# A change to a kernel

A Trainium2 kernel in Tile. Each change is traced through the code before it is run; then its result is given, and at the end why.

## The inputs

From the reference program:

~~~python
D_MODEL = 1024
BATCH = 1
SEQ = 256
DEPTH = 2
DEC_BATCH = 1
DEC_SEQ = 512
PAST_LEN = 128
GRID_W = 64
ROPE_THETA = 10000.0
NORM_EPS = 1e-6
NEG_INF = -1e30
MLA_HEADS = 8
MLA_NOPE = 64
MLA_ROPE = 32
MLA_V = 64
MLA_DQK = MLA_NOPE + MLA_ROPE
MLA_Q_RANK = 384
MLA_KV_RANK = 256
MLA_QBLK = 128
MLA_WIDTH = MLA_HEADS * MLA_V
DIL_PAIRS = ((128, 1), (512, 4), (2048, 16))
DIL_GROUPS = 3
DIL_HPG = 4
DIL_HD = 64
DIL_HEADS = DIL_GROUPS * DIL_HPG
DIL_WIDTH = DIL_HPG * DIL_HD
NA_HEADS = 8
NA_HD = 64
NA_KH = 8
NA_KW = 16
NA_WIDTH = NA_HEADS * NA_HD
N_BRANCH = 3
IN_SIZES = (MLA_Q_RANK, MLA_KV_RANK, MLA_ROPE, MLA_WIDTH, 3 * DIL_HEADS * DIL_HD, DIL_WIDTH, 3 * NA_HEADS * NA_HD, NA_WIDTH, N_BRANCH * D_MODEL)
D_IN = 384 + 256 + 32 + 512 + 2304 + 256 + 1536 + 512 + 3072
kernel_name = 'hybrid_mla_dilated_natten_encoder'
_drawn_inputs = setup_inputs
def setup_inputs(seed: int = 0) -> dict:
    key = jax.random.key(seed)
    ks = jax.random.split(key, 18)
    f32 = jnp.float32
    nrm = lambda k, shape, sc: jax.random.normal(k, shape, f32) * sc
    return {
        'x_prompt': nrm(ks[0], (BATCH, SEQ, D_MODEL), 1.0),
        'x_sample': nrm(ks[1], (DEC_BATCH, DEC_SEQ, D_MODEL), 1.0),
        'c_prompt': nrm(ks[2], (BATCH, D_MODEL), 1.0),
        'c_sample': nrm(ks[3], (DEC_BATCH, D_MODEL), 1.0),
        'w_ada': nrm(ks[4], (DEPTH, D_MODEL, 3 * D_MODEL), 0.5 * D_MODEL ** -0.5),
        'b_ada': nrm(ks[5], (DEPTH, 3 * D_MODEL), 0.01),
        'g_pre': 1.0 + nrm(ks[6], (DEPTH, D_MODEL), 0.02),
        'g_post': 1.0 + nrm(ks[7], (DEPTH, D_MODEL), 0.02),
        'w_in': nrm(ks[8], (DEPTH, D_MODEL, D_IN), D_MODEL ** -0.5),
        'g_q': 1.0 + nrm(ks[9], (DEPTH, MLA_Q_RANK), 0.02),
        'w_uq': nrm(ks[10], (DEPTH, MLA_Q_RANK, MLA_HEADS * MLA_DQK), MLA_Q_RANK ** -0.5),
        'g_kv': 1.0 + nrm(ks[11], (DEPTH, MLA_KV_RANK), 0.02),
        'w_ukv': nrm(ks[12], (DEPTH, MLA_KV_RANK, MLA_HEADS * (MLA_NOPE + MLA_V)), MLA_KV_RANK ** -0.5),
        'rpb': nrm(ks[13], (DEPTH, NA_HEADS, 2 * NA_KH - 1, 2 * NA_KW - 1), 0.1),
        'w_pa': nrm(ks[14], (DEPTH, MLA_WIDTH, D_MODEL), MLA_WIDTH ** -0.5),
        'w_pb': nrm(ks[15], (DEPTH, DIL_WIDTH, D_MODEL), DIL_WIDTH ** -0.5),
        'w_pc': nrm(ks[16], (DEPTH, NA_WIDTH, D_MODEL), NA_WIDTH ** -0.5),
        'w_out': nrm(ks[17], (DEPTH, D_MODEL, D_MODEL), D_MODEL ** -0.5),
    }
def setup_inputs(seed=0):
    import zlib
    import numpy as np
    out = dict(_drawn_inputs(seed))
    spreads = {}
    factors = {'b_ada': 2.83, 'g_pre': 4.409, 'g_post': 6.316, 'g_q': 8.0, 'g_kv': 8.0, 'rpb': 3.418}
    for name, (base, spread) in spreads.items():
        noise = np.random.default_rng([zlib.crc32(name.encode()), seed]).standard_normal(out[name].shape)
        drawn = base * np.exp(spread * noise) if base else spread * noise
        out[name] = __import__('jax').numpy.asarray(drawn.astype(out[name].dtype))
    for name, factor in factors.items():
        out[name] = (out[name] * factor).astype(out[name].dtype)
    return out
~~~

## The kernel

This version passes the check below. Parts that the changes do not touch are left out, as marked.

~~~python
import math
from contextlib import ExitStack
import numpy as np
import concourse.bass as bass
import concourse.tile as tile
from concourse import bass_isa, mybir
from concourse._compat import with_exitstack
from concourse.masks import make_identity
F32 = mybir.dt.float32
F32R = mybir.dt.float32r
BF16 = mybir.dt.bfloat16
AF = mybir.ActivationFunctionType
ALU = mybir.AluOpType
AX = mybir.AxisListType
RED = bass_isa.ReduceOp
P = 128
D = 1024
KT = 8
NS, NP_ = 512, 256
T = NS + NP_
DEPTH = 2
EPS = 1e-6
NEG = -1e30
NFEAT = 60
NPZ = 1
PS = dict(mm=3, s=4, t=2, o=2)
HOLD = 6
NW = (0, 64, 192, 256)
EARLY = (1, 3, 2)
F_CQ, F_CKV, F_KR, F_GA, F_B, F_GB, F_C, F_GC, F_MG = 0, 3, 5, 6, 10, 22, 24, 32, 36
C_B, C_PRE, C_POST, C_GQ, C_GKV, NCOL = 0, 24, 32, 40, 43, 45
GROUPS = ((0, NS), (NS, NP_))
def psum(name):
    return dict(name=name, space=bass.MemoryType.PSUM)
@with_exitstack
def trunk_kernel(ctx, tc, x_t, c_row, c_col, w_ada0, w_ada, cols, w_feat, w_val, w_uqk, w_qr, w_uv, w_pj, w_o,
                 bias_s, bias_p, rope_t, mask_b, mask_c, y_t):
    nc = tc.nc
    depth = w_feat.shape[0]
    pool = ctx.enter_context(tc.tile_pool(name="main", bufs=1))
    dram = ctx.enter_context(tc.tile_pool(name="scratch", bufs=1, space=bass.MemoryType.DRAM))
    ps_mm = ctx.enter_context(tc.tile_pool(name="ps_mm", bufs=PS["mm"], space=bass.MemoryType.PSUM))
    ps_s = ctx.enter_context(tc.tile_pool(name="ps_s", bufs=PS["s"], space=bass.MemoryType.PSUM))
    ps_t = ctx.enter_context(tc.tile_pool(name="ps_t", bufs=PS["t"], space=bass.MemoryType.PSUM))
    ps_o = ctx.enter_context(tc.tile_pool(name="ps_o", bufs=PS["o"], space=bass.MemoryType.PSUM))
    BUFS = dict(tq=4, wo=3 * HOLD, cv=14, st=11, rp=4, go=4, f=1)
    BUFS.update()
    RINGS = dict(q=(4, 1024), wh=(4, NS), wl=(4, NS), s=(6, NS), wr=(3, 1024), z=(16, 4), z4=(3, 2 * KT))
    RINGS.update()
    SINGLE = dict(hm=2 * KT * T, pz=NPZ * 2 * NS, rope=2 * NS, ident=P, ones=P, mb=640, mc=512, col=depth * NCOL,
                  ada=depth * 48, gpost=depth * 16, ab=depth * KT * 4, eps=1)
    ROUNDED = ("hm", "pz", "q", "wh", "wl")
    def U(tag, dt=F32, name=None):
        return pool.tile([P, T], dt, tag=tag, name=name or tag, bufs=BUFS[tag])
    def TQ():
        return pool.tile([P, 1024], F32, tag="tq", name="tq", bufs=BUFS["tq"])
    sizes = dict(SINGLE, **{k: n * w for k, (n, w) in RINGS.items()})
    part = {}
    for dt, names in ((F32R, [k for k in sizes if k in ROUNDED]), (F32, [k for k in sizes if k not in ROUNDED])):
        total = -(-sum(sizes[k] for k in names) // 16) * 16
        fixed = pool.tile([P, total], dt, name=f"fixed{len(names)}", bufs=1)
        at = 0
        for k in names:
            part[k] = fixed[:, at:at + sizes[k]]
            at += sizes[k]
    def ring(name):
        n, width = RINGS[name]
        t = part[name]
        state = dict(i=0)
        def take():
            i = state["i"]
            state["i"] = (i + 1) % n
            return t[:, i * width:(i + 1) * width]
        return take
    Q, S, WR, WH, WL, Z, Z4_ = (ring(k) for k in ("q", "s", "wr", "wh", "wl", "z", "z4"))
    def SP(name="sp"):
        return ps_s.tile([P, NS], F32, tag="s", name=name)
    rope = part["rope"].rearrange("p (a n) -> p a n", a=2)
    def Z4(name):
        return Z4_().rearrange("p (k g) -> p k g", g=2)
    def f(ap):
        return ap.bitcast(F32)
    ident, ones, eps = part["ident"], part["ones"], part["eps"]
    make_identity(nc, ident)
    nc.vector.memset(ones, 1.0)
    mb, mc = part["mb"].bitcast(BF16), part["mc"].bitcast(BF16)
    col = part["col"].rearrange("p (l n) -> p l n", n=NCOL)
    ada = part["ada"].rearrange("p (l g n) -> p l g n", l=depth, g=2)
    gpost = part["gpost"].rearrange("p (l g n) -> p l g n", l=depth, g=2)
    ab_ = part["ab"].rearrange("p (l k a b) -> p l k a b", l=depth, k=KT, a=2)
    ab = [[ab_[:, l, k] for k in range(KT)] for l in range(depth)]
    pz_ = part["pz"]
    pz = [[pz_[:, (2 * i + j) * NS:(2 * i + j + 1) * NS] for j in range(2)] for i in range(NPZ)]
    th_scr = dram.tile([depth, 24, P, T], F32, name="th_scr")
    o_scr = dram.tile([depth, 10, P, T], F32, name="o_scr")
    y_scr = dram.tile([P, KT, T], F32, name="y_scr")
# ... lines 97 to 99 left out
    jobs = []
    def sub_lo(out, a, b, eng=None):
        if eng is None:
            state["lo"] += 1
            eng = nc.gpsimd if state["lo"] % 2 else nc.vector
        eng.tensor_sub(out, a, b)
    def load_split(src, n, keep=None):
        raw = WR()
        nc.sync.dma_start(out=raw[:, :n], in_=src)
        parts = []
        w = 384 if keep else 512
        for o in range(0, n, w):
            m = min(w, n - o)
            if keep:
                t = U(keep, F32R)
                hi, lo = t[:, :w], t[:, w:]
            else:
                hi, lo = WH(), WL()
            nc.scalar.copy(hi[:, :m], raw[:, o:o + m])
            sub_lo(lo[:, :m], raw[:, o:o + m], f(hi[:, :m]))
            parts.append((hi, lo))
        return w // P, parts
    def feat_mm(src, nk, act, name="mm", c0=0, parts=None, groups=(0, 1)):
        if parts is None:
            parts = load_split(src, nk * 128)
        outs = []
        for g in (0, 1):
            if g in groups:
                outs.append(ps_mm.tile([P, GROUPS[g][1]], F32, tag=f"g{g}", name=f"{name}{g}"))
            else:
                outs.append(None)
        for k in range(nk):
# ... lines 132 to 135 left out
            ah, al = act[k]
            for wi, (w, a) in enumerate(((hi, ah), (hi, al), (lo, ah))):
                for g in range(2):
                    if outs[g] is not None:
                        nc.tensor.matmul(outs[g], w[:, wsl], a[g],
                                         start=(k == 0 and wi == 0), stop=(k == nk - 1 and wi == 2))
        return outs
    def evac(outs, dst, fn):
        for g, (o, n) in enumerate(GROUPS):
            fn(dst[:, o:o + n], outs[g])
    def ones_sum(tiles, g, space, tag):
        tot = space.tile([P, GROUPS[g][1]], F32, tag=tag, name="tot")
        for i, x in enumerate(tiles):
            nc.tensor.matmul(tot, ones, x, start=(i == 0), stop=(i == len(tiles) - 1))
        return tot
    def rstd_of(items):
        for dst, ssum, n, t in items:
            nc.scalar.activation(t, ssum, AF.Ln, bias=eps[:, 0:1], scale=1.0 / n)
        for dst, ssum, n, t in items:
            nc.scalar.activation(dst, t, AF.Exp, scale=-0.5)
        for dst, ssum, n, t in items:
            v = U("rp", name="rv")[:, :dst.shape[-1]]
            nc.vector.tensor_scalar(v, ssum, 1.0 / n, EPS, ALU.mult, ALU.add)
            nc.scalar.activation(t, dst, AF.Square)
            nc.vector.scalar_tensor_tensor(t, t, -0.5, v, ALU.mult, ALU.mult)
            nc.vector.scalar_tensor_tensor(dst, t, 1.5, dst, ALU.add, ALU.mult)
    def add_square(acc, x, first):
        if first:
            nc.scalar.activation(acc, x, AF.Square)
        else:
            sq = U("rp", name="sq")[:, :x.shape[-1]]
            nc.scalar.activation(sq, x, AF.Square)
            nc.vector.tensor_add(acc, acc, sq)
    def split_to(tag, x, lo_eng=None):
        hi = U(tag, F32R, name="hi")
        lo = U(tag, F32R, name="lo")
        nc.scalar.copy(hi, x)
        sub_lo(lo, x, f(hi), lo_eng)
        return hi, lo
    def by_group(pair):
        return tuple(tuple(t[:, o:o + n] for o, n in GROUPS) for t in pair)
    hm = [[part["hm"][:, KT * (i * T + o):KT * (i * T + o + n)].rearrange("p (k n) -> p k n", k=KT)
           for g, (o, n) in enumerate(GROUPS)] for i in range(2)]
    def act_tiles(name):
        return hm
    def act_list(a):
        return [tuple(tuple(a[i][g][:, k] for g in range(2)) for i in range(2)) for k in range(KT)]
    nc.sync.dma_start(out=col, in_=cols)
    nc.vector.memset(eps, EPS)
    zero = S()
    nc.vector.memset(zero, 0.0)
    for z2 in pz:
        for z in z2:
            nc.vector.tensor_copy(z, zero)
    def load_c():
        out = []
        for g in range(2):
            c, t = (part["s"][:, i * 1024:(i + 1) * 1024] for i in (g, 2))
            nc.sync.dma_start(out=c, in_=c_row[g].partition_broadcast(P))
            nc.scalar.activation(t, c, AF.Tanh, scale=0.5)
            nc.vector.tensor_scalar(t, t, 0.5, 0.5, ALU.mult, ALU.add)
            nc.vector.tensor_mul(c, c, t)
            out.append(c)
        return out
    def ada_tile(l, j, cact, w):
        nc.sync.dma_start(out=w, in_=w_ada[l, j])
        for g in range(2):
            junk = part["s"][:, 2048:3072]
            nc.vector.scalar_tensor_tensor(junk, w, 1.0, cact[g], ALU.mult, ALU.mult,
                                           accum_out=ada[:, l, g, j:j + 1])
    def ada_first():
        c = Z4("c")
        t = Z4("t")
        nc.sync.dma_start(out=c, in_=c_col)
        nc.scalar.activation(t, c, AF.Tanh, scale=0.5)
        nc.vector.tensor_scalar(t, t, 0.5, 0.5, ALU.mult, ALU.add)
        nc.vector.tensor_mul(c, c, t)
        cact = load_c()
        for j in range(KT):
            w = TQ()
            nc.sync.dma_start(out=w, in_=w_ada0[j])
            row = SP("adar")
            for k in range(KT):
                nc.tensor.matmul(row[0:2, 0:P], c[:, k], w[:, k * P:k * P + P], start=(k == 0), stop=(k == KT - 1))
            rs = U("rp", name="rows")
            nc.scalar.copy(rs[0:2, 0:P], row[0:2, 0:P])
            tp = ps_t.tile([P, NS], F32, tag="t", name="adat")
            nc.tensor.transpose(tp[:, 0:2], rs[0:2, 0:P], ident[0:2, 0:2])
            m = ab[0][j]
            nc.vector.tensor_scalar(m[:, :, 0], tp[:, 0:2], col[:, 0, C_B + 8 + j:C_B + 9 + j], 1.0, ALU.add, ALU.add)
            nc.vector.tensor_scalar(m[:, :, 0], m[:, :, 0], col[:, 0, C_PRE + j:C_PRE + j + 1], None, ALU.mult)
            ada_tile(0, j, cact, TQ())
            nc.vector.tensor_scalar(m[:, :, 1], ada[:, 0, :, j], col[:, 0, C_B + j:C_B + j + 1], None, ALU.add)
    def ada_finish(l):
        for g in range(2):
            lo = 0 if l else 16
            nc.vector.tensor_add(ada[:, l, g, lo:24], ada[:, l, g, lo:24], col[:, l, C_B + lo:C_B + 24])
            nc.vector.tensor_mul(gpost[:, l, g], ada[:, l, g, 16:24], col[:, l, C_POST:C_POST + 8])
            if l:
                t = Z4("t")
                nc.vector.tensor_scalar(t[:, :, 0], ada[:, l, g, 8:16], 1.0, None, ALU.add)
                nc.vector.tensor_mul(t[:, :, 0], t[:, :, 0], col[:, l, C_PRE:C_PRE + 8])
                for k in range(KT):
                    nc.vector.tensor_copy(ab[l][k][:, g, 0:1], t[:, k, 0:1])
                    nc.vector.tensor_copy(ab[l][k][:, g, 1:2], ada[:, l, g, k:k + 1])
    def make_h(l, xs, h, g, tot=None):
        o, n = GROUPS[g]
        if tot is None:
            tot = ps_s.tile([P, n], F32, tag="s", name="tot")
            for k in range(KT):
                sq = U("rp", name="sq")[:, :n]
                nc.scalar.activation(sq, xs[k][:, o:o + n], AF.Square)
                nc.tensor.matmul(tot, ones, sq, start=(k == 0), stop=(k == KT - 1))
        rs = U("go", name="rs")[:, :n]
        rstd_of([(rs, tot, D, U("rp", name="rt")[:, :n])])
        for k in range(KT):
            x = xs[k][:, o:o + n]
            m = ab[l][k]
            nc.vector.tensor_mul(x, x, rs)
            nc.scalar.activation(x, x, AF.Identity, bias=m[:, g, 1:2], scale=m[:, g, 0:1])
            nc.scalar.copy(h[0][g][:, k], x)
            sub_lo(h[1][g][:, k], x, f(h[0][g][:, k]))
    def rope_tables(i):
        nc.sync.dma_start(out=rope, in_=rope_t[:, 2 * i:2 * i + 2])
        return rope[:, 0], rope[:, 1]
    def win_ap(t):
        a = t[:, :]
        return bass.AP(tensor=a.tensor, offset=a.offset, ap=[a.ap[0], [192, 2], [64, 2], [1, 256]])
    def w4(ap):
        return ap.rearrange("p (a b) q -> p a b q", a=2)
    def out_half(o_ps, o_t, odd, segs):
        rows = slice(64, 128) if odd else slice(0, 64)
        other = slice(0, 64) if odd else slice(64, 128)
        for dv, sv in segs:
            nc.scalar.copy(dv(o_t[rows]), sv(o_ps[other]))
            nc.vector.tensor_add(dv(o_t[rows]), dv(o_t[rows]), sv(o_ps[rows]))
    def softmax_t(src, nm, sign, p, nq, hi, lo):
        nk = NS // nq
        d = Z()
        for i in range(nq):
            c = slice(i * nk, i * nk + nk)
            nc.scalar.activation(p[:, c], src[:, c], AF.Exp, bias=nm[:, i:i + 1], scale=sign, accum_out=d[:, i:i + 1])
        nc.vector.reciprocal(d[:, :nq], d[:, :nq])
        for i in range(nq):
            c = slice(i * nk, i * nk + nk)
            nc.vector.tensor_scalar(p[:, c], p[:, c], d[:, i:i + 1], None, ALU.mult)
        tp = ps_t.tile([P, 4, P], F32, tag="t", name="tp")
        for i in range(4):
            nc.tensor.transpose(tp[:, i], p[:, i * P:(i + 1) * P], ident)
        nc.scalar.copy(hi, tp)
        nc.vector.tensor_sub(lo, tp, f(hi))
    def half(e):
        return slice(64 * e, 64 * e + 64)
    def q_stack(src_of, e, perm, scale=1.0):
        r, r2 = half(e), half(1 - e)
        t = U("st", F32R, name="qs")
        for g, (o, n) in enumerate(GROUPS):
            for (d, s_), (d2, _) in zip(perm(t[r, o:o + n], src_of(g)[r], g), perm(t[r2, o:o + n], src_of(g)[r], g)):
                nc.scalar.activation(d, s_, AF.Copy, scale=scale)
                nc.vector.scalar_tensor_tensor(d2, s_, scale, f(d), ALU.mult, ALU.subtract)
        return t
    def k_stack(src_of, e, perm, lo, e_lo):
        r, r2 = half(e), half(1 - e)
        t = U("st", F32R, name="ka")
        for g, (o, n) in enumerate(GROUPS):
            for (d, s_), (d2, _), (b, _) in zip(perm(t[r, o:o + n], src_of(g)[r], g),
                                                perm(t[r2, o:o + n], src_of(g)[r], g),
                                                perm(lo[half(e_lo), o:o + n], src_of(g)[r], g)):
                nc.scalar.copy(d, s_)
                nc.scalar.copy(d2, s_)
                nc.vector.tensor_sub(b, s_, f(d))
        return t
    def plain(dst, src, g):
        return [(dst, src)]
    def gate_tile(l, idx, h):
        gp = feat_mm(w_feat[l, idx], KT, h, name="gate")
        u = U("go", name="u")
        for g, (o, n) in enumerate(GROUPS):
            nc.scalar.activation(u[:, o:o + n], gp[g], AF.Tanh, scale=0.5)
            nc.vector.scalar_tensor_tensor(u[:, o:o + n], u[:, o:o + n], 1.0, gp[g], ALU.add, ALU.mult)
        return u
    def finish_pair(l, j, o_t, u, den=None):
        if den is not None:
            nc.vector.reciprocal(den, den)
            nc.gpsimd.tensor_mul(o_t, o_t, den)
        nc.vector.scalar_tensor_tensor(o_t, o_t, 0.5, u, ALU.mult, ALU.mult)
        nc.sync.dma_start(out=o_scr[l, j], in_=o_t)
    def rope_tile(outs, cos, sin, half, dst):
        x = dst
        xs = U("rp", name="xs")
        evac(outs, x, nc.scalar.copy)
        for b in range(0, P, 2 * half):
            nc.sync.dma_start(out=xs[b:b + half], in_=x[b + half:b + 2 * half])
            nc.sync.dma_start(out=xs[b + half:b + 2 * half], in_=x[b:b + half])
        for o, n in GROUPS:
            nc.vector.tensor_mul(x[:, o:o + n], x[:, o:o + n], cos[:, :n])
            nc.vector.tensor_mul(xs[:, o:o + n], xs[:, o:o + n], sin[:, :n])
        nc.vector.tensor_add(x, x, xs)
    def branch_a(l, h):
        cos_a, sin_a = rope_tables(0)
        cq = []
        for j in range(5):
            outs = feat_mm(w_feat[l, F_CQ + j], KT, h, name="cq", parts=first.pop(j, None))
            x = U("st", name="cqr")
            evac(outs, x, nc.scalar.copy)
            cq.append(x)
        outs = feat_mm(w_feat[l, F_KR], KT, h, name="kr")
        kr = U("rp", name="kr")
        rope_tile(outs, cos_a, sin_a, 16, kr)
        krs = U("st", F32R, name="krs")
        krt = U("rp", F32R, name="krt")
        nc.scalar.copy(krs[0:64], kr[0:64])
        nc.scalar.copy(krt[64:128], kr[64:128])
        nc.vector.tensor_sub(krs[64:128], kr[64:128], f(krt[64:128]))
        early(l, h, EARLY[1])
        cn, items, rss = [], [], []
        for lo, hi, n in ((0, 3, 384), (3, 5, 256)):
            acc = U("go", name="acc")
            for i in range(lo, hi):
                add_square(acc, cq[i], i == lo)
            rss.append(U("go", name="rs"))
            rt = U("rp", name="rt")
            for g, (o_, w) in enumerate(GROUPS):
                tot = ones_sum([acc[:, o_:o_ + w]], g, *((ps_s, "s") if lo == 0 else (ps_t, "t") if g == 0 else (ps_o, "o")))
                items.append((rss[-1][:, o_:o_ + w], tot, n, rt[:, o_:o_ + w]))
        rstd_of(items)
        for (lo, hi, c), rs in zip(((0, 3, C_GQ), (3, 5, C_GKV)), rss):
            for i in range(lo, hi):
                nc.vector.scalar_tensor_tensor(cq[i], cq[i], col[:, l, c + i - lo:c + i - lo + 1], rs,
                                               ALU.mult, ALU.mult)
                cn.append(split_to("cv", cq[i]))
        cqn, ckvn = [by_group(x) for x in cn[:3]], [by_group(x) for x in cn[3:]]
        scale = 1.0 / math.sqrt(96.0)
        qr_hl = None
        va = None
        for pr in range(4):
            if pr % 2 == 0:
                (wh, wl), = load_split(w_uv[l, pr // 2], 512)[1]
                va = [U("cv", F32R, name="va") for _ in range(4)]
                for t in range(6):
                    vp = ps_mm.tile([P, 256], F32, tag="g1", name="vp")
                    n = 0
                    for k in range(2):
                        for (a, w) in ((0, wh), (0, wl), (1, wh)):
                            nc.tensor.matmul(vp, cn[3 + k][a][:, t * 128:(t + 1) * 128], w[:, k * 256:(k + 1) * 256],
                                             start=(n == 0), stop=(n == 5))
                            n += 1
                    store_v(va, t, vp)
                outs = feat_mm(w_qr[l, pr // 2], 3, cqn, name="qr")
                qr = U("rp", name="qr")
                rope_tile(outs, cos_a, sin_a, 16, qr)
                qr_hl = (U("rp", F32R, name="qrh"), U("rp", F32R, name="qrl"))
                nc.scalar.activation(qr_hl[0], qr, AF.Copy, scale=scale)
                nc.vector.scalar_tensor_tensor(qr_hl[1], qr, scale, f(qr_hl[0]), ALU.mult, ALU.subtract)
            parts = load_split(w_uqk[l, pr], 640)
            qo = feat_mm(None, 3, cqn, name="qn", parts=parts)
            qn = []
            for e in range(2):
                qs = q_stack(lambda g: qo[g], e, plain, scale)
                qrs = U("st", F32R, name="qrs")
                i = (pr % 2) * 2 + e
                for b in range(4):
                    nc.sync.dma_start(out=f(qrs[32 * b:32 * b + 32]), in_=f(qr_hl[b % 2][32 * i:32 * i + 32]))
                qn.append((qs, qrs))
            ko = feat_mm(None, 2, ckvn, name="kn", parts=parts, c0=3)
# ... lines 401 to 403 left out
            early(l, h, EARLY[0])
            o_t = U("go", name="o_t")
            for e in range(2):
                hd = (pr % 2) * 2 + e
                (qs, qrs), ka = qn[e], kn[e]
                prods = ((qs, ka), (qs[half(e)], kb[half(e)]), (qrs, krs))
                for g in range(2):
                    o_ps = ps_o.tile([P, NS], F32, tag="o", name="o_ps")
                    if g == 0:
                        for qp in range(2):
                            hi, lo = Q(), Q()
                            hv, lv = (x.rearrange("p (k r q) -> p k r q", k=4, r=2) for x in (hi, lo))
                            for i in range(2):
                                q0 = qp * 256 + i * 128
                                sp = SP()
                                for j, (a, w) in enumerate(prods):
                                    nc.tensor.matmul(sp, a[:, q0:q0 + 128], w[:, 0:NS], start=(j == 0), stop=(j == 2))
                                nm = Z()
                                nc.vector.tensor_reduce(nm[:, 0:1], sp, axis=AX.X, op=ALU.max, negate=True)
                                softmax_t(sp, nm, 1.0, S(), 1, hv[:, :, i], lv[:, :, i])
                            for k in range(4):
                                for j, x in enumerate((hi, lo)):
                                    nc.tensor.matmul(o_ps[:, qp * 256:qp * 256 + 256], vslice(va, hd, k),
                                                     x[:, k * 256:k * 256 + 256],
                                                     start=(k == 0 and j == 0), stop=(k == 3 and j == 1))
                        out_half(o_ps, o_t, e, [(lambda a: a[:, 0:NS], lambda a: a)])
                    else:
                        hi, lo = Q()[:, :NS], Q()[:, :NS]
                        sp = SP()
                        for i in range(2):
                            q0 = NS + i * 128
                            for j, (a, w) in enumerate(prods):
                                nc.tensor.matmul(sp[:, i * 256:i * 256 + 256], a[:, q0:q0 + 128], w[:, NS:T],
                                                 start=(j == 0), stop=(j == 2))
# ... lines 438 to 444 left out
    def blocks(t):
        return t.rearrange("p (b q) -> p b q", q=P)
    def dense_pv(o_ps, hi, lo, v):
        for k in range(2):
            for j, x in enumerate((hi, lo)):
                nc.tensor.matmul(o_ps[:, 0:256], v(k), blocks(x)[:, k:4:2], start=(k == 0 and j == 0),
                                 stop=(k == 1 and j == 1))
    def store_v(slots, t, vp):
        b, i = (t // 3) * 2, t % 3
        v3 = vp.rearrange("p (h d) -> p h d", d=64)
        pieces = (((b, 0, 0, 4),), ((b, 512, 0, 2), (b + 1, 0, 2, 4)), ((b + 1, 256, 0, 4),))[i]
        for s, c0, h0, h1 in pieces:
            dst = slots[s][:, c0:c0 + (h1 - h0) * 128].rearrange("p (h e d) -> p h e d", e=2, d=64)
            nc.scalar.copy(dst[:, :, 0], v3[:, h0:h1])
            nc.vector.tensor_sub(dst[:, :, 1], v3[:, h0:h1], f(dst[:, :, 0]))
    def vslice(slots, hd, t):
        b, i = (t // 3) * 2, t % 3
        if i == 0:
            s, c = b, hd * 128
        elif i == 1:
            s, c = (b, 512 + hd * 128) if hd < 2 else (b + 1, (hd - 2) * 128)
        else:
            s, c = b + 1, 256 + hd * 128
        return slots[s][:, c:c + 128]
    def value_group(l, idx, tok):
        slots = [U("cv", F32R, name="vb") for _ in range(4)]
        acc = [ps_mm.tile([P, NS], F32, tag=tag, name="vp") for tag in ("g0", "g0", "g1")]
# ... lines 472 to 486 left out
    SB = (4, 2)
    def strided(ap, g):
        return ap.rearrange("p (i s) -> p s i", s=SB[g])
    def tok_b(h, d):
        def tok(k):
            def pick(t, i):
                g, t_ = (0, t) if t < 4 else (1, t - 4)
                a = h[i][g][:, k]
                return a[:, t_ * 128:t_ * 128 + 128] if d == 1 else strided(a, g)[:, t_]
            return pick
        return tok
    mb0 = mb[:, 0:768].rearrange("p (v q) -> p v q", q=256)
    def mbd(gi, g):
        i = 768 + 128 * ((gi - 1) * 2 + g)
        return mb[:, i:i + 128]
    def perm_b(d):
        def perm(dst, src, g):
            if d == 1:
                return [(dst, src)]
            return [(dst.rearrange("p (s i) -> p s i", s=SB[g]), strided(src, g))]
        return perm
    def branch_b(l, h, hl):
# ... lines 509 to 511 left out
        for hd in range(4):
# ... lines 513 to 545 left out
            for g, (o, n) in enumerate(GROUPS):
# ... lines 547 to 551 left out
                def across(out, op):
                    nc.vector.tensor_tensor(strided(out[:, :n], g), v1, v2, op=op)
                    if g == 0:
                        nc.vector.tensor_tensor(out.rearrange("p (a q) -> p a q", q=256),
                                                out.rearrange("p (a q) -> p a q", q=256), ta3[:, 0:4:3], op=op)
                        for t in (1, 2):
                            ow = out[:, NW[t]:NW[t] + 256]
                            nc.vector.tensor_tensor(ow, ow, ta3[:, t], op=op)
                    else:
                        for t in (0, 1):
                            nc.vector.tensor_tensor(out[:, :256], out[:, :256], ta3[:, t], op=op)
# ... lines 563 to 583 left out
                o_ps = ps_o.tile([P, NS], F32, tag="o", name="o_ps")
# ... lines 585 to 613 left out
            if e == 1:
                u = gate_tile(l, F_GB + hd // 2, hl)
                finish_pair(l, 4 + hd // 2, o_t, u, den)
    def colmajor(ap, rows):
        return ap.rearrange("p (r c) -> p c r", r=rows)
    def tok_c(h):
        def tok(k):
            c = []
            for i in range(2):
                x = U("rp", F32R, name="hc")
                for g, (o, n) in enumerate(GROUPS):
                    rows = n // 64
                    nc.scalar.copy(x[:, o:o + n].rearrange("p (c r) -> p c r", r=rows), colmajor(f(h[i][g][:, k]), rows))
                c.append(x)
            return lambda t, i: c[i][:, t * 128:t * 128 + 128]
        return tok
    def perm_ck(dst, src, g):
        rows = GROUPS[g][1] // 64
        return [(dst.rearrange("p (c r) -> p c r", r=rows), colmajor(src, rows))]
    def perm_cq(dst, src, g):
        (d, s_), = perm_ck(dst, src, g)
        return [(d[:, 8:64], s_[:, 0:56]), (d[:, 0:8], s_[:, 56:64])] if g == 0 else [(d, s_)]
    def branch_c(l, h, hl):
        vc = None
        for pr in range(4):
# ... lines 639 to 645 left out
            u = gate_tile(l, F_GC + pr, hl)
            o_t = U("go", name="o_t")
            for e in range(2):
                hd = pr * 2 + e
                qs, ka = qs2[e], ks2[e]
                prods = ((qs, ka), (qs[half(e)], kb[half(e)]))
                for g, (o, n) in enumerate(GROUPS):
                    bm = S()
                    if g == 0:
                        nc.scalar.dma_start(out=bm[:, 256:512], in_=bias_s[l, hd])
                        nc.gpsimd.tensor_add(bm[:, 0:128], bm[:, 384:512], mc[:, 0:128])
                        nc.gpsimd.tensor_add(bm[:, 128:256], bm[:, 256:384], mc[:, 128:256])
                        nc.gpsimd.tensor_add(bm[:, 256:512], bm[:, 256:512], mc[:, 256:512])
                        hi, lo = Q(), Q()
                    else:
                        nc.scalar.dma_start(out=bm, in_=bias_p[l, hd])
                        nc.gpsimd.tensor_add(bm, bm, mc[:, 512:1024])
                        hi, lo = Q()[:, :NS], Q()[:, :NS]
                    for j2 in range(0, n // P, 2):
                        sp, p, nm = SP(), S(), Z()
                        for i in range(2):
                            j = j2 + i
                            ca = slice(i * 256, i * 256 + 256)
                            for m, (a, w) in enumerate(prods):
                                kk = w[:, o:o + n]
                                if g == 0:
                                    kk = blocks(kk)[:, 0:4:3] if j == 0 else kk[:, (j - 1) * P:(j + 1) * P]
                                nc.tensor.matmul(sp[:, ca], a[:, o + j * P:o + j * P + P], kk,
                                                 start=(m == 0), stop=(m == 1))
                            b0 = min(j, 1) * 256
                            nc.vector.tensor_tensor_reduce(out=p[:, ca], in0=sp[:, ca], in1=bm[:, b0:b0 + 256],
                                                           op0=ALU.add, op1=ALU.min, scale=-1.0, scalar=3.0e38,
                                                           accum_out=nm[:, i:i + 1])
                        hb, lb = (blocks(x)[:, j2 * 2:j2 * 2 + 4] for x in (hi, lo))
                        softmax_t(p, nm, -1.0, p, 2, hb, lb)
                    o_ps = ps_o.tile([P, NS], F32, tag="o", name="o_ps")
                    if g == 0:
                        for k, i0, i1, st in ((0, 0, 3, 2), (2, 5, 7, 1), (1, 3, 5, 1), (3, 1, 8, 6)):
                            ob = blocks(o_ps)[:, 0:4:3] if k == 3 else o_ps[:, k * P:(k + 2) * P]
                            for j, x in enumerate((hi, lo)):
                                nc.tensor.matmul(ob, vslice(vc, hd % 4, k), blocks(x)[:, i0:i1:st],
                                                 start=(k == 0 and j == 0), stop=(k == 3 and j == 1))
                    else:
# ... lines 689 to 699 left out
    def merge_gate(l, idx, h, th):
        mg = feat_mm(w_feat[l, F_MG + idx], KT, h, name="mg")
        for g, (o_, n) in enumerate(GROUPS):
            nc.scalar.activation(th[:, o_:o_ + n], mg[g], AF.Tanh, scale=0.5)
    def early(l, h, n):
        for _ in range(n):
            idx = 23 - len(ahead)
            th = U("f", name="the")
            merge_gate(l, idx, h, th)
            nc.sync.dma_start(out=th_scr[l, idx], in_=th)
            ahead.add(idx)
    def do_jobs(n, cact):
        for la, ja in jobs[:n]:
            ada_tile(la, ja, cact, TQ())
        del jobs[:n]
    def merge(l, h):
        mixed = []
        cact = load_c() if jobs else None
        n_jobs = -(-len(jobs) // 22)
        for b, (j0, nk) in enumerate(((0, 4), (4, 2), (6, 4))):
            o = []
            for k in range(nk):
                x = U("rp", name="ox")
                nc.sync.dma_start(out=x, in_=o_scr[l, j0 + k])
                o.append(split_to("st", x))
            for j in range(KT):
                th = U("go", name="th")
                if b * 8 + j in ahead:
                    nc.sync.dma_start(out=th, in_=th_scr[l, b * 8 + j])
                else:
                    merge_gate(l, b * 8 + j, h, th)
                parts = load_split(w_pj[l, j, :, j0 * 128:(j0 + nk) * 128], nk * 128)[1]
                pps = []
                for g, (o_, n) in enumerate(GROUPS):
                    i = 0
                    pp = SP("pp")[:, :n]
                    pps.append(pp)
                    for k in range(nk):
                        hi, lo = parts[0]
                        ws = slice(k * 128, k * 128 + 128)
                        for w, a in ((hi, 0), (hi, 1), (lo, 0)):
                            nc.tensor.matmul(pp, w[:, ws], o[k][a][:, o_:o_ + n],
                                             start=(i == 0), stop=(i == 3 * nk - 1))
                            i += 1
# ... lines 744 to 746 left out
                else:
                    dst = th
                for g, (o_, n) in enumerate(GROUPS):
                    nc.vector.scalar_tensor_tensor(dst[:, o_:o_ + n], th[:, o_:o_ + n], 1.0, pps[g], ALU.add, ALU.mult)
                if b:
                    nc.gpsimd.tensor_add(mixed[j], mixed[j], th)
                do_jobs(n_jobs, cact)
        if l == 0:
            for i in range(depth):
                ada_finish(i)
        return mixed
    def project(l, mixed, last):
        m = act_tiles("m")
        for j in range(KT):
            for g, (o, n) in enumerate(GROUPS):
                x = mixed[j][:, o:o + n]
                nc.scalar.activation(m[0][g][:, j], x, AF.Copy, scale=0.5)
                nc.vector.scalar_tensor_tensor(m[1][g][:, j], x, 0.5, f(m[0][g][:, j]), ALU.mult, ALU.subtract)
        ms = act_list(m)
        outs = [U("st", name="o") for _ in range(KT)]
        accs = U("go", name="acc")
        rs = U("go", name="rs")
        src = x_t if l == 0 else y_scr
        h = None if last else act_tiles("h")
        parts = {}
        def tiles(js, groups):
            for j in js:
                if j not in parts:
                    parts[j] = (load_split(w_o[l, j], 1024) if len(groups) > 1
                                else load_split(w_o[l, j], 1024, "wo"))
                op = feat_mm(None, KT, ms, name="op", parts=parts[j], groups=groups)
                for g in groups:
                    o_, n = GROUPS[g]
                    nc.scalar.copy(outs[j][:, o_:o_ + n], op[g])
                    add_square(accs[:, o_:o_ + n], outs[j][:, o_:o_ + n], j == 0)
        tiles(range(KT - HOLD), (0, 1))
        for g, (o_, n) in enumerate(GROUPS):
            tiles(range(KT - HOLD, KT), (g,))
            rg = rs[:, o_:o_ + n]
            rstd_of([(rg, ones_sum([accs[:, o_:o_ + n]], g, ps_s, "s"), D, U("rp", name="rt")[:, :n])])
            for j in range(KT):
                x, o = S()[:, :n], outs[j][:, o_:o_ + n]
                nc.sync.dma_start(out=x, in_=src[:, j, o_:o_ + n])
                nc.vector.scalar_tensor_tensor(o, o, gpost[:, l, g, j:j + 1], rg, ALU.mult, ALU.mult)
                (nc.gpsimd if j % 2 else nc.vector).tensor_add(o, o, x)
                nc.sync.dma_start(out=(y_t if last else y_scr)[:, j, o_:o_ + n], in_=o)
            if not last:
                make_h(l + 1, outs, h, g)
        return h
    xs = []
    for k in range(KT):
        x = U("cv", name="x")
        nc.sync.dma_start(out=x, in_=x_t[:, k])
        xs.append(x)
    nc.sync.dma_start(out=mb, in_=mask_b)
    nc.sync.dma_start(out=mc, in_=mask_c)
    acc = U("go", name="acc")
    for k in range(KT):
        add_square(acc, xs[k], k == 0)
    tots = [ones_sum([acc[:, o:o + n]], g, ps_s, "s") for g, (o, n) in enumerate(GROUPS)]
    for j in range(2):
        first[j] = load_split(w_feat[0, F_CQ + j], 1024)
    ada_first()
    h = act_tiles("h")
    for g in range(2):
        make_h(0, xs, h, g, tots[g])
    jobs += [(0, j) for j in range(16, 24)] + [(i, j) for i in range(1, depth) for j in range(24)]
    for l in range(depth):
        hl = act_list(h)
        ahead.clear()
        branch_a(l, hl)
        branch_b(l, h, hl)
        branch_c(l, h, hl)
        mixed = merge(l, hl)
        h = project(l, mixed, l == depth - 1)
def _feature_tiles(w_in):
    cut = dict(cq=0, ckv=384, kr=640, ga=672, b=1184, gb=3488, c=3744, gc=5280, mg=5792)
    ix = []
    for j in range(5):
        ix.append(np.arange(128) + 128 * j)
    ix.append(cut["kr"] + np.tile(np.arange(32), 4))
    for j in range(4):
        ix.append(cut["ga"] + 128 * j + np.arange(128))
    head = np.arange(64)
    def qb(s, g, hd):
        return cut["b"] + s * 768 + (g * 4 + hd) * 64 + head
    for hd in range(4):
        ix += [np.concatenate([qb(0, g, hd), qb(1, g, hd)]) for g in range(3)]
    for j in range(2):
        ix.append(cut["gb"] + 128 * j + np.arange(128))
    for pr in range(4):
        for s in range(2):
            ix.append(cut["c"] + s * 512 + pr * 128 + np.arange(128))
    for j in range(4):
        ix.append(cut["gc"] + 128 * j + np.arange(128))
    for j in range(24):
        ix.append(cut["mg"] + 128 * j + np.arange(128))
    ix = np.stack(ix)
    L = w_in.shape[0]
    w = w_in[:, :, ix.reshape(-1)].reshape(L, KT, P, NFEAT, P)
    return w.transpose(0, 3, 2, 1, 4).reshape(L, NFEAT, P, KT * P)
def _value_tiles(w_in):
    starts = [1184 + 1536 + 256 * g for g in range(3)] + [3744 + 1024 + 256 * g for g in range(2)]
    L = w_in.shape[0]
    out = [w_in[:, :, s:s + 256].reshape(L, 2, 4, P, 256).transpose(0, 1, 3, 2, 4).reshape(L, 2, P, 1024)
           for s in starts]
    return np.stack(out, 1)
def _chunk(w, cols):
    L, K, _ = w.shape
    s = w[:, :, cols]
    return s.reshape(L, K // P, P, len(cols)).transpose(0, 2, 1, 3).reshape(L, P, -1)
def _rope_tables():
    pos = np.arange(NS, dtype=np.float32)
    out = []
    for dim in (32, 64):
        half = dim // 2
        inv = np.float32(10000.0) ** (-np.arange(half, dtype=np.float32) * np.float32(2.0) / np.float32(dim))
        ang = (pos[None, :] * inv.astype(np.float32)[:, None]).astype(np.float32)
        c, s = np.cos(ang), np.sin(ang)
        out.append(np.tile(np.concatenate([c, c]), (P // dim, 1)))
        out.append(np.tile(np.concatenate([-s, s]), (P // dim, 1)))
    return np.stack(out, 1).astype(np.float32)
def _grid_tiles():
    q, k = np.arange(P)[:, None], np.arange(256)[None, :]
    def pair(qc, qr, kc, kr):
        cs = np.clip(qc - 8, 0, 48)
        return (kr - qr + 7, kc - qc + 15), (kc >= cs) & (kc < cs + 16)
    kc = k // 8 + 0 * q
    edge_q = (q // 8 + 56) % 64
    edge_k = np.where(kc < 16, kc, kc + 32)
    sample = [pair(edge_q, q % 8, edge_k, k % 8), pair(q // 8 + 8, q % 8, kc, k % 8)]
    prompt = [pair(q // 4 + 32 * j, q % 4, k // 4, k % 4) for j in range(2)]
    return sample, prompt
def _masks():
    import ml_dtypes
    k = np.arange(P)[:, None]
    q = np.arange(256)[None, :]
    qq = np.arange(P)[None, :]
    b = [abs(k - (q + off)) <= 64 for off in (0, -64, -128)]
    b += [abs(k - qq) <= 64, k % 2 == qq % 2, k % 4 == qq % 4, k % 8 == qq % 8]
    mb = np.where(np.concatenate(b, 1), 0.0, NEG).astype(ml_dtypes.bfloat16)
    mc = np.where(np.concatenate([np.concatenate([x[1] for x in t], 1) for t in _grid_tiles()], 1), 0.0, NEG)
    mc = mc.astype(ml_dtypes.bfloat16)
    return mb, mc
def _layout(i):
    f32 = np.float32
    a = {k: np.asarray(v) for k, v in i.items()}
    L = a["w_in"].shape[0]
    xt = np.concatenate([a["x_sample"][0], a["x_prompt"][0]]).T.reshape(KT, P, T).transpose(1, 0, 2)
    crow = np.concatenate([a["c_sample"], a["c_prompt"]])
    ccol = crow.reshape(2, KT, P).transpose(2, 1, 0)
    wada = a["w_ada"].transpose(0, 2, 1).reshape(L, 24, P, D)
    wada0 = a["w_ada"][0, :, 1024:2048].reshape(KT, P, KT, P).transpose(2, 1, 0, 3).reshape(KT, P, 1024)
    colv = np.concatenate([a[k].reshape(L, -1, P) for k in ("b_ada", "g_pre", "g_post", "g_q", "g_kv")], 1)
    uq = a["w_uq"].reshape(L, 384, 8, 96)
# ... lines 902 to 911 left out
    wo = np.stack([_chunk(a["w_out"], r(128) + 128 * j) for j in range(KT)], 1)
    rp = np.pad(a["rpb"], ((0, 0), (0, 0), (0, 0), (64, 64)))
    sample, prompt = _grid_tiles()
    def spread(t):
        (ro, co), _ = t
        ro, co = np.broadcast_arrays(ro, co)
        return rp[:, :, ro, co + 64]
    bs = spread(sample[1])
    bp = np.concatenate([spread(t) for t in prompt], 3)
    mb, mc = _masks()
    return dict(x_t=xt, c_row=crow, c_col=ccol, w_ada0=wada0, w_ada=wada, cols=colv.transpose(2, 0, 1), w_feat=_feature_tiles(a["w_in"]),
                w_val=_value_tiles(a["w_in"]), w_uqk=wuqk, w_qr=wqr, w_uv=wuv, w_pj=wpj, w_o=wo,
                bias_s=bs, bias_p=bp, rope_t=_rope_tables(), mask_b=mb, mask_c=mc)
_NAMES = ["x_t", "c_row", "c_col", "w_ada0", "w_ada", "cols", "w_feat", "w_val", "w_uqk", "w_qr", "w_uv", "w_pj", "w_o",
          "bias_s", "bias_p", "rope_t", "mask_b", "mask_c"]
def kernel(**inputs):
    import concourse.bacc as _bacc
# ... lines 929 to 932 left out
    for name in _NAMES:
        v = np.ascontiguousarray(lay[name])
        arrays[f"in_{name}_dram"] = v
        args.append(nc.dram_tensor(f"in_{name}_dram", v.shape, mybir.dt.from_np(v.dtype), kind="ExternalInput").ap())
    args.append(nc.dram_tensor("out_0_dram", (P, KT, T), F32, kind="ExternalOutput").ap())
    with tile.TileContext(nc, auto_bufs=True, schedule_with_timeline_sim=True) as tc:
        trunk_kernel(tc, *args)
    r = _run(nc, [arrays], core_ids=[0])
# ... lines 941 to 944 left out
~~~

## The check

Each version is built for the chip and then run in the instruction-level simulator with its race detector on. The run must end, and the outputs must be finite and agree with the reference within bounds. A version can fail by a data race, a semaphore race, a deadlock, NaN or inf, wrong values, a read of memory that it has not written, or a refusal by the build. The simulator fills memory that was never written with NaN and refuses most reads of bytes that still belong to an earlier tile. Tile gives a tile its slot at its first write; tiles of one tag take their slots in the order in which the code first writes them, while other ready work may be reordered; a deadlock over slots is found when the kernel is built.

## Change 1, to the kernel above

~~~diff
--- before.py
+++ after.py
@@ -203,7 +203,7 @@
             junk = part["s"][:, 2048:3072]
             nc.vector.scalar_tensor_tensor(junk, w, 1.0, cact[g], ALU.mult, ALU.mult,
                                            accum_out=ada[:, l, g, j:j + 1])
-    def ada_first():
+    def ada_first(xs, rs, h):
         c = Z4("c")
         t = Z4("t")
         nc.sync.dma_start(out=c, in_=c_col)
@@ -226,6 +226,8 @@
             nc.vector.tensor_scalar(m[:, :, 0], m[:, :, 0], col[:, 0, C_PRE + j:C_PRE + j + 1], None, ALU.mult)
             ada_tile(0, j, cact, TQ())
             nc.vector.tensor_scalar(m[:, :, 1], ada[:, 0, :, j], col[:, 0, C_B + j:C_B + j + 1], None, ALU.add)
+            for g, (o, n) in enumerate(GROUPS):
+                h_step(0, j, g, xs[j][:, o:o + n], rs[:, o:o + n], h)
     def ada_finish(l):
         for g in range(2):
             lo = 0 if l else 16
@@ -238,23 +240,22 @@
                 for k in range(KT):
                     nc.vector.tensor_copy(ab[l][k][:, g, 0:1], t[:, k, 0:1])
                     nc.vector.tensor_copy(ab[l][k][:, g, 1:2], ada[:, l, g, k:k + 1])
-    def make_h(l, xs, h, g, tot=None):
+    def h_step(l, k, g, x, rs, h):
+        m = ab[l][k]
+        nc.vector.scalar_tensor_tensor(x, x, m[:, g, 0:1], rs, ALU.mult, ALU.mult)
+        nc.scalar.activation(h[0][g][:, k], x, AF.Identity, bias=m[:, g, 1:2])
+        nc.vector.scalar_tensor_tensor(h[1][g][:, k], x, m[:, g, 1:2], f(h[0][g][:, k]), ALU.add, ALU.subtract)
+    def make_h(l, xs, h, g):
         o, n = GROUPS[g]
-        if tot is None:
-            tot = ps_s.tile([P, n], F32, tag="s", name="tot")
-            for k in range(KT):
-                sq = U("rp", name="sq")[:, :n]
-                nc.scalar.activation(sq, xs[k][:, o:o + n], AF.Square)
-                nc.tensor.matmul(tot, ones, sq, start=(k == 0), stop=(k == KT - 1))
+        tot = ps_s.tile([P, n], F32, tag="s", name="tot")
+        for k in range(KT):
+            sq = U("rp", name="sq")[:, :n]
+            nc.scalar.activation(sq, xs[k][:, o:o + n], AF.Square)
+            nc.tensor.matmul(tot, ones, sq, start=(k == 0), stop=(k == KT - 1))
         rs = U("go", name="rs")[:, :n]
         rstd_of([(rs, tot, D, U("rp", name="rt")[:, :n])])
         for k in range(KT):
-            x = xs[k][:, o:o + n]
-            m = ab[l][k]
-            nc.vector.tensor_mul(x, x, rs)
-            nc.scalar.activation(x, x, AF.Identity, bias=m[:, g, 1:2], scale=m[:, g, 0:1])
-            nc.scalar.copy(h[0][g][:, k], x)
-            sub_lo(h[1][g][:, k], x, f(h[0][g][:, k]))
+            h_step(l, k, g, xs[k][:, o:o + n], rs, h)
     def rope_tables(i):
         nc.sync.dma_start(out=rope, in_=rope_t[:, 2 * i:2 * i + 2])
         return rope[:, 0], rope[:, 1]
@@ -798,18 +799,18 @@
         x = U("cv", name="x")
         nc.sync.dma_start(out=x, in_=x_t[:, k])
         xs.append(x)
-    nc.sync.dma_start(out=mb, in_=mask_b)
-    nc.sync.dma_start(out=mc, in_=mask_c)
     acc = U("go", name="acc")
     for k in range(KT):
         add_square(acc, xs[k], k == 0)
-    tots = [ones_sum([acc[:, o:o + n]], g, ps_s, "s") for g, (o, n) in enumerate(GROUPS)]
+    rs, rt = U("go", name="rs"), U("rp", name="rt")
+    rstd_of([(rs[:, o:o + n], ones_sum([acc[:, o:o + n]], g, ps_s, "s"), D, rt[:, o:o + n])
+             for g, (o, n) in enumerate(GROUPS)])
     for j in range(2):
         first[j] = load_split(w_feat[0, F_CQ + j], 1024)
-    ada_first()
     h = act_tiles("h")
-    for g in range(2):
-        make_h(0, xs, h, g, tots[g])
+    ada_first(xs, rs, h)
+    nc.sync.dma_start(out=mb, in_=mask_b)
+    nc.sync.dma_start(out=mc, in_=mask_c)
     jobs += [(0, j) for j in range(16, 24)] + [(i, j) for i in range(1, depth) for j in range(24)]
     for l in range(depth):
         hl = act_list(h)
~~~

### Trace

1. Hunks in order.
   - Hunk 1: `ada_first()` becomes `ada_first(xs, rs, h)`; only the signature changes.
   - Hunk 2: at the end of each `j` trip, two `h_step` calls (g = 0, 1), taking `xs[j]`, `rs[:, o:o + n]` and `h`. They touch tag "cv" tiles, `ab[0][j]`, and the `hm` part.
   - Hunk 3: new `h_step`; `make_h` loses `tot=None` and calls `h_step`. It touches ps_s tag "s", tags "rp" and "go", and `hm`. Calls of `sub_lo` and one ACT copy disappear.
   - Hunk 4: mask loads move after `ada_first`; `rs`, `rt` and `rstd_of` are computed ahead of the first `load_split`; `h` is created before `ada_first`; the layer-0 `make_h` loop is removed.

2. Hunk 4, the new statistics. `rs, rt = U("go", name="rs"), U("rp", name="rt")` are [128, 768] each. The list gives two items: g = 0 with columns 0:512 and g = 1 with 512:768. `ones_sum` takes a ps_s "s" tile of width 512, then 256; the tag has 4 buffers, so two live totals fit. In `rstd_of`, Ln writes `rt`, Exp writes `rs`, then each item draws `v = U("rp", name="rv")`. Are the "rp" slots enough? The earlier `sq` tiles (k = 1..7, seven of them) die one by one after their `tensor_add`, so `rt` and two `v` fit in 4. After that, all 768 columns of the outer `rs` tile are written on 128 partitions. Tag "go" holds `acc` and `rs`, 2 of 4.

3. Hunk 4, the masks. `mb` and `mc` are written by `nc.sync.dma_start(out=mb, in_=mask_b)` and its neighbour, before the loop over layers. The printed readers, `mb0`/`mbd` for branch_b and `mc[:, 0:128]` in branch_c, come in that loop. Tile orders a read after a tracked write, so the move leaves no unwritten read.

4. Hunk 3, operands of `h_step`. `scalar_tensor_tensor(x, x, m[:, g, 0:1], rs, mult, mult)` has SBUF inputs that all start at partition 0, and a [128, 1] pointer scalar. `activation(h[0][g][:, k], x, AF.Identity, bias=m[:, g, 1:2])` computes x + bias and writes the F32R part; the old code also wrote F32R from ACT. The last line forms (x + bias) minus the rounded high part, a VectorE write into F32R as in `q_stack`. Is the arithmetic the same? x * scale * rstd + bias, high and low, agrees with the removed sequence up to fp32 rounding. Nothing wrong in the helper itself.

5. Hunk 3, `sub_lo` parity. Eight calls per group vanish, 16 per layer, so `state["lo"] % 2` is unchanged for every later call. The alternation between GpSimd and VectorE stays as it was.

6. Hunk 3, the `make_h` callers. The only remaining printed call is `make_h(l + 1, outs, h, g)` in `project`. There `rs = U("go", name="rs")[:, :n]` is already group width, and it is passed whole with `xs[k][:, o:o + n]`. For g = 0 both are 512 wide, for g = 1 both are 256. This closes.

7. Hunk 2, the writers of `m`. For j = 0: `m = ab[0][0]`; `m[:, :, 0]` is written from `tp[:, 0:2]` plus column data, then multiplied by C_PRE; `m[:, :, 1]` is written from `ada[:, 0, :, 0]`, which `ada_tile(0, 0, ...)` fills through `accum_out` for g = 0 and 1. `h_step` follows both. The same holds for j = 3 and j = 7 with their own `ab` entries.

8. Hunk 2, who writes `rs` under that name before `h_step`? The parameter `rs` enters as the finished "go" tile. Lines between the first two hunks are unchanged, so the loop body still contains:
   `rs = U("rp", name="rows")`
   `nc.scalar.copy(rs[0:2, 0:P], row[0:2, 0:P])`
   `nc.tensor.transpose(tp[:, 0:2], rs[0:2, 0:P], ident[0:2, 0:2])`
   That assignment rebinds the parameter. Does anything rebind it to the statistics before `h_step(0, j, g, xs[j][:, o:o + n], rs[:, o:o + n], h)`? Between them stand only `tp`, `m`, the `tensor_scalar` calls and `ada_tile`; none assigns `rs`. So `h_step` receives the "rows" tile in every trip.

9. By hand, j = 0. The "rows" tile is a fresh [128, 768] tile of tag "rp". Written: partitions 0..1, columns 0..127, 256 elements of 98,304. Read for g = 0: partitions 0..127, columns 0..511. Read for g = 1: partitions 0..127, columns 512..767. In the g = 1 read no element at all has been written under this tile; in the g = 0 read only the corner has.

10. What lies in that slot? "rp" first writes in order: seven `sq`, then `rt`, then two `v`, ten in all, then "rows" of j = 0 as the eleventh. With 4 slots every slot has already been handed out, so the unwritten part of "rows" is bytes left by an `sq`, `rt` or `v` tile, or bytes never written at all if a narrower `v` were the only user of some columns. The `sq` and `rt` tiles are full 768 wide, so leftover data is the likely content. The check refuses most reads of bytes that still belong to an earlier tile; a never-written byte would be NaN. Either way the read is outside what "rows" wrote.

11. Middle trip j = 3 and last trip j = 7: a new "rows" tile each time, the same 2 by 128 corner written, the same full read. Could a schedule help? No: Tile orders by accesses, and no instruction writes the rest of this tile, so every schedule reads it. The outer "go" `rs` tile is then never read in layer 0. For completeness, the corner itself holds the raw adaptive row, so values would be wrong even without the refusal.

12. Could the build stop first? Shapes match (512 with 512, 256 with 256), dtypes are F32, memories are SBUF, and the tile has at least one write, so it has a slot. TQ has 4 buffers and two are drawn per trip, each released after its readers; "rp" holds one "rows" per trip with its last reader in `h_step`. No slot cycle is visible. Lines 97 to 99, with `state` and `first`, are left out and not needed here.

13. Weighing. The one fault is certain on every schedule: the rebinding of `rs` makes `h_step` read the mostly unwritten "rows" tile in the first trip of `ada_first`. The read is met before wrong values can reach an output, and before any later branch. The forecast is a failure by a read of memory not written under that tile; wrong values or NaN would be only the later consequence.

Verdict before the run: it reads memory that it has not written, or goes out of bounds (chance of passing: 2 in 100).

### Result

The version read memory that it had not written, or went out of bounds.

~~~text
RuntimeError: Attempt to read data for sbuf tensor rows_179 (id: 29) accessed memory that's potentially conflicting with
  - rv_136 (line 54, id: 26)
~~~

## Trying a fix

Step 8 found this fault: the local `rs = U("rp", name="rows")` rebinds the parameter. The message's `rows_179` (id 29) is that tile, and `rv_136` (id 26) is an earlier "rp" tile from `rstd_of` whose bytes `h_step` meets beyond the written corner. A distinct local name restores the statistics.

~~~diff
--- before.py
+++ after.py
@@ -218,8 +218,8 @@
             for k in range(KT):
                 nc.tensor.matmul(row[0:2, 0:P], c[:, k], w[:, k * P:k * P + P], start=(k == 0), stop=(k == KT - 1))
-            rs = U("rp", name="rows")
-            nc.scalar.copy(rs[0:2, 0:P], row[0:2, 0:P])
+            rows = U("rp", name="rows")
+            nc.scalar.copy(rows[0:2, 0:P], row[0:2, 0:P])
             tp = ps_t.tile([P, NS], F32, tag="t", name="adat")
-            nc.tensor.transpose(tp[:, 0:2], rs[0:2, 0:P], ident[0:2, 0:2])
+            nc.tensor.transpose(tp[:, 0:2], rows[0:2, 0:P], ident[0:2, 0:2])
             m = ab[0][j]
             nc.vector.tensor_scalar(m[:, :, 0], tp[:, 0:2], col[:, 0, C_B + 8 + j:C_B + 9 + j], 1.0, ALU.add, ALU.add)
~~~

With `rows` as the local name, `h_step` receives the "go" tile, whose 768 columns `rstd_of` has written on all partitions, and the transpose still reads the written 2 by 128 corner. No tile or byte is added. The "go" tag holds `acc` and `rs` within four slots. The remaining risk is a fault hidden behind the first, such as rounding in the new `h_step` or its order against the moved mask loads; neither looks likely to fail. Chance of passing: 89 in 100.

The patched version passed the check.

The pass confirms that the rebinding was what stopped the run and shows no second fault. The patch cures the fault: `h_step` now reads the statistics. It adds no order and gives up no part of the change. The pass covers the patched version as a whole; no run tested the moved mask loads or the new `h_step` alone, and the patched version was not run on a chip.

## Why change 1 failed

The deciding rule is the stated check: most reads of bytes that still belong to an earlier tile are refused.

In the passing kernel the same local name was harmless: `ada_first` had no parameter `rs`, and `make_h` made and read its own `rs`.

A chip would be harmed too (not run): by the code, x would be scaled by leftover bytes and the raw row in place of the reciprocal norm.

The trace in hindsight. The forecast was right. Step 8 decided it, and steps 9 and 11 recount correctly: 256 of 98,304 elements are written in each trip.

Step 11 is false in "never read in layer 0": `rstd_of` reads that tile back through `nc.scalar.activation(t, dst, AF.Square)` and its last line. Only reads after `rstd_of` are missing.

Step 10 left the slot's former owner open among `sq`, `rt` and `v`; the message settles on an `rv` tile and on leftover bytes rather than NaN.

The wrong values of step 11 come from the same rebinding, and the patched version, which passed, does not have it.

To carry over. When a change adds a parameter to an existing function, check whether an unchanged line of its body assigns that name before the new read. Then compare the region written under the tile now bound with the region read.
